# A change to a kernel

A Trainium2 kernel in raw Bass. Each change is traced through the code before it is run; then its result is given, and at the end why.

## The inputs

From the reference program:

~~~python
D_MODEL = 2048
BATCH = 1
SEQ = 512
DEPTH = 1
HEAD_DIM = 128
GDN_HEADS = 8
GDN_WIDTH = GDN_HEADS * HEAD_DIM
GDN_CONV = 4
GDN_CHUNK = 64
MOBA_HEADS = 8
MOBA_WIDTH = MOBA_HEADS * HEAD_DIM
MOBA_BLOCK = 256
MOBA_TOPK = 3
MOBA_QCHUNK = 32
ROPE_THETA = 10000.0
EPS = 1e-6
N_BRANCH = 2
SPLIT_SIZES = [3 * GDN_WIDTH, GDN_WIDTH, GDN_HEADS, GDN_HEADS,
               3 * MOBA_WIDTH, MOBA_WIDTH, N_BRANCH * D_MODEL]
SPLIT_POINTS = [int(s) for s in np.cumsum(SPLIT_SIZES)[:-1]]
IN_COLS = int(sum(SPLIT_SIZES))
kernel_name = "hybrid_gdn_moba_gated_merge"
_drawn_inputs = setup_inputs
def setup_inputs(seed: int = 0) -> dict:
    key = jax.random.key(seed)
    ks = jax.random.split(key, 14)
    f32 = jnp.float32
    x = jax.random.normal(ks[0], (BATCH, SEQ, D_MODEL), f32)
    norm_w = 1.0 + 0.02 * jax.random.normal(ks[1], (DEPTH, D_MODEL), f32)
    w_in = jax.random.normal(ks[2], (DEPTH, D_MODEL, IN_COLS), f32) * D_MODEL ** -0.5
    gdn_conv_w = jax.random.normal(ks[3], (DEPTH, GDN_CONV, 3 * GDN_WIDTH), f32) * GDN_CONV ** -0.5
    gdn_a_log = jnp.log(jax.random.uniform(ks[4], (DEPTH, GDN_HEADS), f32, 1.0, 16.0))
    dt = jnp.exp(jax.random.uniform(ks[5], (DEPTH, GDN_HEADS), f32, np.log(1e-3), np.log(1e-1)))
    gdn_dt_bias = dt + jnp.log(-jnp.expm1(-dt))
    gdn_norm_w = 1.0 + 0.02 * jax.random.normal(ks[6], (DEPTH, HEAD_DIM), f32)
    moba_q_norm_w = 1.0 + 0.02 * jax.random.normal(ks[7], (DEPTH, HEAD_DIM), f32)
    moba_k_norm_w = 1.0 + 0.02 * jax.random.normal(ks[8], (DEPTH, HEAD_DIM), f32)
    w_out_gdn = jax.random.normal(ks[9], (DEPTH, GDN_WIDTH, D_MODEL), f32) * GDN_WIDTH ** -0.5
    w_out_moba = jax.random.normal(ks[10], (DEPTH, MOBA_WIDTH, D_MODEL), f32) * MOBA_WIDTH ** -0.5
    w_o = jax.random.normal(ks[11], (DEPTH, D_MODEL, D_MODEL), f32) * D_MODEL ** -0.5
    return {"x": x, "norm_w": norm_w, "w_in": w_in, "gdn_conv_w": gdn_conv_w,
            "gdn_a_log": gdn_a_log, "gdn_dt_bias": gdn_dt_bias, "gdn_norm_w": gdn_norm_w,
            "moba_q_norm_w": moba_q_norm_w, "moba_k_norm_w": moba_k_norm_w,
            "w_out_gdn": w_out_gdn, "w_out_moba": w_out_moba, "w_o": w_o}
def setup_inputs(seed=0):
    import zlib
    import numpy as np
    out = dict(_drawn_inputs(seed))
    spreads = {}
    factors = {'norm_w': 5.157, 'gdn_norm_w': 8.0, 'moba_q_norm_w': 8.0, 'moba_k_norm_w': 8.0}
    for name, (base, spread) in spreads.items():
        noise = np.random.default_rng([zlib.crc32(name.encode()), seed]).standard_normal(out[name].shape)
        drawn = base * np.exp(spread * noise) if base else spread * noise
        out[name] = __import__('jax').numpy.asarray(drawn.astype(out[name].dtype))
    for name, factor in factors.items():
        out[name] = (out[name] * factor).astype(out[name].dtype)
    return out
~~~

## The kernel

This version passes the check below. Parts that the changes do not touch are left out, as marked.

~~~python
from contextlib import ExitStack
import numpy as np
import concourse.bass as bass
from concourse import mybir
F32 = mybir.dt.float32
F32R = mybir.dt.float32r
ALU = mybir.AluOpType
ACT = mybir.ActivationFunctionType
AX_X = mybir.AxisListType.X
P = 128
D = 2048
T = 512
NT = T // P
KT = D // P
H = 8
W = H * P
EPS = 1e-6
# ... lines 18 to 24 left out
SCALE = float(P) ** -0.5
LNSCALE = float(np.log(SCALE))
STRIPES = (("gk", COL_GDN + W), ("gq", COL_GDN), ("gv", COL_GDN + 2 * W), ("gz", COL_GDN + 3 * W),
# ... lines 28 to 36 left out
(C_ID, C_TRIU, C_DMASK, C_CMASK, C_STRICT, C_M16, C_L32, C_L64) = range(8)
NCONST = 8
(HC_G, HC_CG, HC_B, HC_NB, HC_NBE, HC_KD, HC_GL) = range(7)
NHC = 7
R_CONV, R_GW, R_QW, R_KW = 0, 96, 97, 98
# ... lines 42 to 56 stand in the diff
 p3_done resid x3_loaded out_stored
""".split()
def hybrid_layer(nc, x, norm_w, w_in, gdn_conv_w, gdn_a_log, gdn_dt_bias, gdn_norm_w, moba_q_norm_w,
                 moba_k_norm_w, w_out_gdn, w_out_moba, w_o, consts, rope, out):
    xs = x[0]
# ... lines 62 to 68 left out
    ctx = ExitStack()
    with ctx:
        def sb(name, shape, dt=F32, at=ctx):
            return at.enter_context(nc.sbuf_tensor(name, shape, dt))
        s = {n: ctx.enter_context(nc.semaphore(n)) for n in SEMS}
        bank = [ctx.enter_context(nc.psum_tensor(f"bank{i}", [P, 512], F32)) for i in range(8)]
        PJ = bank[0:2]
        G0, G1, G2 = bank[2:5]
        A0, A1, A2 = bank[5:8]
        h_hi = sb("h_hi", [P, KT, T], F32R)
        h_lo = sb("h_lo", [P, KT, T], F32R)
# ... lines 80 to 87 stand in the diff
        lnscale = sb("lnscale", [P, 1])
        sg = sb("sg", [P, 2, 2, T])
        mgt = sb("mgt", [P, 2, T])
        baT = sg[:4 * H, 0, 0, :]
        ab = mgt[:, 1, P:P + NT * 2 * H].rearrange("p (t c) -> p t c", t=NT)
# ... lines 93 to 95 left out
        area = ExitStack()
        tmp = ExitStack()
        w16 = sb("w16", [P, KT, 2 * H], at=tmp)
        w16s = sb("w16_split", [P, KT, 2, 2 * H], F32R, at=tmp)
        rows = sb("rows", [P, P], at=tmp)
        xt = sb("x_tiles", [P, NT, D], at=tmp)
# ... lines 102 to 115 stand in the diff
        qkT = sb("qkT", [P, T], at=area)
        st = [sb(f"state{i}", [P, P], at=area) for i in range(2)]
        zA = sb("zA", [P, T], at=area)
        hcol = sb("hcol", [P, NHC, NT], at=area)
# ... lines 120 to 126 stand in the diff
        qr = sb("q_rope", [P, T], at=area)
        vT = sb("vT", [P, T], at=area)
        stat = sb("softmax_stats", [P, 4, NT], at=area)
        cst = sb("cst", [P, NCONST, P], at=area)
        area.close()
        late = ExitStack()
        act_raw = sb("act_raw", [P, 2, D], at=ctx)
        o_split = sb("o_split", [P, OCH, 2, 4, T], F32R, at=late)
        late.close()
        x3 = sb("x_residual", [P, NT, 512], at=ctx)
        y3 = sb("out_tiles", [P, NT, 512], at=ctx)
        def o_hi(o):
            return o_split[:, o // 4, 0, o % 4, :]
        def o_lo(o):
# ... lines 141 to 143 left out
        Eg, L2, Yt = w2_, w2_, w2_
        dTs, L4 = w0_, w0_
        Up, U2, XTt = w1_, w1_, w1_
        Ud, U4, vn = w3_, w3_, w3_
        Ld, L8, o1 = w4_, w4_, w4_
        Ln = lm[0]
        probs = [bv, pr1]
        dest = {"gk": rawc["gk"][:, 4:], "gq": rawc["gq"][:, 4:], "gv": rawc["gv"][:, 4:], "gz": zA[:],
                "bk": pt[:, 0, :], "bq": pt[:, 1, :], "bv": bv[:], "bz": zB[:]}
# ... lines 153 to 166 left out
        def _(sp):
# ... lines 168 to 175 left out
            sp.dma_start(w16[:], w_in3[:, :, COL_BETA:COL_BETA + 2 * H]).then_inc(s["w16_loaded"], 16)
# ... lines 177 to 180 left out
            def load(n, slot, src):
                sp.dma_start(raw[slot][:].rearrange("p (k c) -> p k c", k=src.shape[1]), src)\
# ... lines 183 to 192 left out
            for row, src in ((R_CONV, gdn_conv_w[0].rearrange("j (c p) -> (j c) p", p=P)),
                             (R_GW, gdn_norm_w), (R_QW, moba_q_norm_w), (R_KW, moba_k_norm_w)):
                sp.dma_start(rows[row:row + src.shape[0], :], src).then_inc(s["rows_loaded"], 16)
# ... lines 196 to 199 left out
            sp.wait_ge(s["x_T"], 4 * NT)
# ... lines 201 to 231 left out
                    if kc == 1:
                        sp.wait_ge(s["win_done"], N3)
                        sp.wait_ge(s["resid"], eb * NT + (NT + 1))
                        sp.dma_start(x3[:], xs.rearrange("(t p) d -> p t d", p=P)[:, :, bass.ds(eb * 512, 512)])\
                            .then_inc(s["x3_loaded"], 16)
# ... lines 237 to 243 stand in the diff
                part = xt[:, t, X_SPLIT:]
                pool.wait_ge(s["x_rstd"], t + 1)
                pool.tensor_scalar(part, part, rsx[:, t:t + 1], None, ALU.mult).then_inc(s["x_rs"], 1)
                pool.wait_ge(s["x_rs"], t + 1)
                pool.tensor_tensor(part, part, nw[:, X_SPLIT:], ALU.mult).then_inc(s["x_scaled_b"], 1)
            pool.wait_ge(s["ba_mm"], 1)
            for k in ("gk", "gq", "gv"):
                pool.memset(rawc[k][:, 0:4], 0.0).then_inc(s["pads"], 1)
            def head(h, p):
# ... lines 253 to 264 left out
                for c, r in ((0, kr), (1, qr)):
                    pool.wait_ge(s["b_n"], 2 * h + c + 1)
                    pool.wait_ge(s["s_mm"], 4 * h)
                    pool.tensor_tensor(r[:], pt[:, c, :], cos, ALU.mult).then_inc(s["b_cos"], 1)
                pool.wait_ge(s["o_2"], h + 1)
                pool.dma_start(o_dram[bass.ds(h, 1)].rearrange("o p t -> p (o t)"), o1[:]).then_inc(s["o_out"], 16)
# ... lines 271 to 280 left out
            pool.wait_ge(s["o_out"], 16 * H)
# ... lines 282 to 306 left out
        def _(pe):
# ... lines 308 to 333 left out
            def four(ps, lhsT, rhs):
                for t in range(NT):
                    mm = pe.matmul(ps[:, tile4(t)], lhsT[:, tile4(t)], rhs[:, tile4(t)], start=True, stop=True)
                return mm
            def turn(ps, src):
                for t in range(NT):
                    mm = pe.transpose(ps[:, tile4(t)], src[:, tile4(t)], ident)
                return mm
            def cgrow(h):
                pe.wait_ge(s["hcol"], h + 1)
                pe.wait_ge(s["st"], 3 * h)
                for t in range(NT):
# ... lines 346 to 356 stand in the diff
            def kk(h):
                pe.wait_ge(s["cg_eg"], h + 1)
                four(G2, cv["gk"], cv["gk"]).then_inc(s["kk_mm"], 1)
            def qk(h):
                pe.wait_ge(s["norm"], 2 * h + 2)
                four(G1, cv["gk"], cv["gq"]).then_inc(s["qk_mm"], 1)
            def UT(h):
                pe.wait_ge(s["kkd"], h + 1)
                pe.wait_ge(s["kdec"], h + 1)
                turn(G0, Up).then_inc(s["UT_mm"], 1)
# ... lines 367 to 369 left out
            def n1(h):
# ... lines 371 to 373 left out
                four(G0, Ud, Ld)
                four(G1, Ld, Ud).then_inc(s["n1_mm"], 1)
            def n2(h):
# ... lines 377 to 379 left out
                four(G0, U2, L2)
                four(G1, L2, U2)
                four(G2, L2, xa).then_inc(s["n2_mm"], 1)
            def n3(h):
# ... lines 384 to 386 left out
                four(G0, U4, L4)
# ... lines 388 to 392 left out
            def vTs(h):
                pe.wait_ge(s["silu"], 3 * h + 3)
                pe.wait_ge(s["U4"], h + 1)
                turn(G1, cv["gv"]).then_inc(s["vT_mm"], 1)
            def ma(h, k):
                src = (xb, xa, xb)[k]
                if k == 0:
                    pe.wait_ge(s["X8"], h + 1)
                    pe.wait_ge(s["L8"], h + 1)
                    pe.wait_ge(s["vb"], h + 1)
                elif k == 1:
                    pe.wait_ge(s["X"], 3 * h + k)
                if k < 2:
                    pe.wait_ge((s["L32m"], s["L64m"])[k], h + 1)
                    four(G0, lm[k + 1], src)
                    mm = turn(G1, src)
                else:
                    for t in range(NT):
                        a, b = tile4h(t)
                        pe.matmul(G0[:P // 2, b], Ln[P // 2:, a], src[P // 2:, b], start=True, stop=True)
                    for t in range(NT):
                        a, b = tile4h(t)
                        mm = pe.transpose(G1[:P // 2, a], src[:P // 2, a], ident[:P // 2, :P // 2])
# ... lines 416 to 426 left out
            def kS(h, t):
                pe.wait_ge(s["st"], 3 * h + t)
                pe.matmul(G1[:, :P], cv["gk"][:, tile4(t)], st[(t - 1) % 2][:], start=True, stop=True)\
                    .then_inc(s["ks_mm"], 1)
            def vnew(h, t):
                if t == 0:
                    pe.wait_ge(s["vb"], h + 1)
                    pe.wait_ge(s["X"], 3 * h + 3)
                else:
                    pe.wait_ge(s["vbk"], 3 * h + t)
                pe.matmul(G1[:, :P], xb[:, tile4(t)], vb[:, tile4(t)], start=True, stop=True).then_inc(s["vn_mm"], 1)
            def outs_(h, t):
                pe.wait_ge(s["vn"], 4 * h + t + 1)
                if t < NT - 1:
                    pe.wait_ge(s["kdec"], h + 1)
                    pe.matmul(G2[:, :P], kdec[:, tile4(t)], vn[:, tile4(t)], start=True, stop=True)\
                        .then_inc(s["st_mm"], 1)
                if t == 0:
                    pe.wait_ge(s["qkd"], h + 1)
                    pe.wait_ge(s["qdec"], h + 1)
                else:
                    pe.matmul(G0[:, tile4(t)], st[(t - 1) % 2][:], qdec[:, tile4(t)], start=True, stop=False)
# ... lines 449 to 461 stand in the diff
                turn(A2, bv).then_inc(s["bvT_mm"], 1)
            def scores(h, t):
                pe.wait_ge(s["b_rope"], 2 * h + 2)
                if t >= 2:
# ... lines 466 to 469 left out
            def pTs(h, t):
                pe.wait_ge(s["s_norm"], 4 * h + t + 1)
                if t == 0:
                    pe.wait_ge(s["bvT"], h + 1)
                else:
                    pe.wait_ge(s["pT"], 4 * h + t)
                for k in range(t + 1):
                    mm = pe.transpose(A2[:, tile4(k)], probs[t % 2][:, tile4(k)], ident)
                mm.then_inc(s["pT_mm"], 1)
            def pv(h):
                pe.wait_ge(s["pT"], 4 * h + 4)
                for k in range(NT):
                    mm = pe.matmul(A0[:, k * P:], vT[:, tile4(k)], pt[:, k, k * P:],
                                   start=(k == 0), stop=(k == NT - 1))
                mm.then_inc(s["pv_mm"], 1)
            def head(h, p):
                def win(w, a, b):
                    window(h * NW + w, w % 2, a, b)
# ... lines 488 to 506 left out
                else:
                    beta_alpha_T()
                    win(1, 0, 7)
                    cumulate()
# ... lines 511 to 524 stand in the diff
                qk(h)
                win(3, 1, 4)
                n1(h)
                win(3, 4, 7)
                n2(h)
# ... lines 530 to 556 left out
                b_ss(h, 0)
# ... lines 558 to 561 left out
                win(5, 11, 14)
                outs_(h, 1)
                win(5, 14, 16)
                kS(h, 2)
                win(6, 0, 2)
# ... lines 567 to 582 stand in the diff
                tok = slice(half * T // 2, (half + 1) * T // 2)
                for k in range(KT):
                    wk = w16s[:, k, :, :].rearrange("p b c -> p (b c)")
                    pe.matmul(A1[:4 * H, tok], wk, h_hi[:, k, tok], start=(k == 0), stop=False)
                    mm = pe.matmul(A1[:4 * H, tok], wk, h_lo[:, k, tok], start=False, stop=(k == KT - 1))
                return mm
            def beta_alpha_T():
                pe.wait_ge(s["ba_copied"], 1)
                for t in range(NT):
                    mm = pe.transpose(A0[:, t * 4 * H:(t + 1) * 4 * H], baT[:, tile4(t)], ident[:4 * H, :4 * H])
                mm.then_inc(s["ba_T"], 1)
            def cumulate():
                pe.wait_ge(s["consts"], 16)
# ... lines 596 to 602 stand in the diff
                for q in range(4):
                    g = 4 * t + q
                    if q in (0, 3):
                        pe.wait_ge((s["x_scaled_a"], s["x_scaled_b"])[q // 3], t + 1)
                    if g >= 4:
                        pe.wait_ge(s["x_lo"], g - 3)
                    for k in range(4):
                        mm = pe.transpose(xbank[q][:, tile4(k)], xt[:, t, (4 * q + k) * P:(4 * q + k + 1) * P], ident)
                    mm.then_inc(s["x_T"], 1)
# ... lines 612 to 615 left out
            pe.transpose(A2[:, :P], rows[:], ident).then_inc(s["rows_T"], 1)
            pe.wait_ge(s["w16_lo"], 1)
            pe.wait_ge(s["x_lo"], 8)
# ... lines 619 to 622 left out
            pe.wait_ge(s["x_lo"], 16)
            beta_alpha(1).then_inc(s["ba_mm"], 1)
# ... lines 625 to 655 left out
            ybank = ((G0, G1), (A0, A1))
            def y(n, slot, u):
                pe.wait_ge(s["lo_ready"], n + 1)
                for b in range(2):
                    pe.wait_ge(s["act_lo"], 2 * b + 2)
                    ps = ybank[u][b]
                    for k in range(H):
                        c = slice((b * H + k) * P, (b * H + k + 1) * P)
                        o = b * H + k
                        pe.matmul(ps[:], w_hi[slot][:, c], o_hi(o), start=(k == 0), stop=False)
                        pe.matmul(ps[:], w_hi[slot][:, c], o_lo(o), start=False, stop=False)
                        mm = pe.matmul(ps[:], w_lo[slot][:, c], o_hi(o), start=False, stop=(k == H - 1))
# ... lines 668 to 704 left out
        def _(act):
            loaded = (s["raw_loaded0"], s["raw_loaded1"])
            act.preload_act_table_set("natural_log_exp_and_others")
            def split(n, slot, at, halves=None):
# ... lines 709 to 713 left out
                act.activation(w_hi[slot][:], raw[slot][:], ACT.Copy).then_inc(s["hi_ready"], 1)
            def sigmoid(ap, sem, n):
                act.activation(ap, ap, ACT.Exp, scale=-1.0).then_inc(sem, 1)
# ... lines 717 to 719 left out
                act.activation(ap, ap, ACT.Exp, scale=-1.0).then_inc(sem, 1)
            def evac(h, w):
                name = STRIPES[w][0]
                act.wait_ge(s["win_done"], h * NW + w + 1)
                if not (isinstance(h, int) and h == 0):
                    if name in ("gk", "gq"):
                        act.wait_ge(s["norm"], 2 * h + w - 1)
                    elif name == "gv":
                        act.wait_ge(s["silu"], 3 * h)
                    elif name == "gz":
                        act.wait_ge(s["o_2"], h)
                    elif name == "bk":
                        act.wait_ge(s["pv_mm"], h)
                    elif name == "bv":
                        act.wait_ge(s["pT_mm"], 4 * h)
                act.activation(dest[name], PJ[w % 2][:], ACT.Copy).then_inc(s["win_evac"], 1)
# ... lines 736 to 739 left out
                act.activation(dT[:], dT[:], ACT.Exp).then_inc(s["cg_dt"], 1)
            def silu(h, c):
                act.wait_ge(s["clampd"], 3 * h + c + 1)
                sigmoid(rawc[("gk", "gq", "gv")[c]][:, 4:], s["sig"], 9 * h + 3 * c)
            def sq(h, c):
# ... lines 745 to 750 stand in the diff
                act.activation(r, (G0, G1)[c][:], ACT.Ln, bias=eps[:, 0:1]).then_inc(s["rn_ln"], 1)
                act.wait_ge(s["rn_ln"], 2 * h + c + 1)
                if c == 0:
                    act.activation(r, r, ACT.Exp, scale=-0.5).then_inc(s["rn"], 1)
                else:
                    act.activation(r, r, ACT.Exp, scale=-0.5, bias=lnscale[:, 0:1]).then_inc(s["rn"], 1)
            def n1(h):
                act.wait_ge(s["n1_mm"], h + 1)
                act.wait_ge(s["qdec"], h + 1)
                act.activation(L2[:], G0[:], ACT.Copy).then_inc(s["L2"], 1)
            def n2(h):
                act.wait_ge(s["n2_mm"], h + 1)
                act.activation(L4[:], G0[:], ACT.Copy).then_inc(s["L4"], 1)
                act.activation(U4[:], G1[:], ACT.Copy).then_inc(s["U4"], 1)
            def n3(h):
                act.wait_ge(s["n3_mm"], h + 1)
                act.activation(L8[:], G0[:], ACT.Copy).then_inc(s["L8"], 1)
            def ma(h, k):
                act.wait_ge(s["ma_mm"], 3 * h + k + 1)
                if k < 2:
                    act.activation(Yt[:], G0[:], ACT.Copy).then_inc(s["Y"], 1)
                else:
                    act.activation(corner(Yt, 1), corner(G0, 1), ACT.Copy).then_inc(s["Y"], 1)
            def vnew(h, t):
                act.wait_ge(s["vn_mm"], 4 * h + t + 1)
                act.activation(vn[:, tile4(t)], G1[:, :P], ACT.Copy).then_inc(s["vn"], 1)
# ... lines 777 to 782 stand in the diff
                act.wait_ge(s["o_ln"], h + 1)
                act.activation(onorm[:], onorm[:], ACT.Exp, scale=-0.5).then_inc(s["o_rn"], 1)
            def zsig(h, b):
                act.wait_ge(s["zclamp"], 2 * h + b + 1)
                sigmoid(zt[:], s["zsig"], 6 * h + 3 * b)
            def b_sq(h, c):
                act.wait_ge(s["win_evac"], NW * h + 5 + c)
                if c == 0:
                    act.wait_ge(s["pv_mm"], h)
# ... lines 792 to 797 stand in the diff
                act.wait_ge(s["b_ln"], 2 * h + c + 1)
                act.activation(pt[:, 2, :], pt[:, 2, :], ACT.Exp, scale=-0.5).then_inc(s["b_rn"], 1)
            def softmax(h, t):
                act.wait_ge(s["s_nmax"], 4 * h + t + 1)
                if t >= 2:
                    act.wait_ge(s["pT_mm"], 4 * h + t - 1)
                elif t == 0:
                    act.wait_ge(s["bvT_mm"], h + 1)
                n = (t + 1) * P
                act.activation(probs[t % 2][:, :n], (A0, A1)[t % 2][:, :n], ACT.Exp, scale=SCALE,
                               bias=stat[:, 1, t:t + 1], accum_out=stat[:, 2, t:t + 1]).then_inc(s["s_exp"], 1)
            def pTc(h, t):
                act.wait_ge(s["pT_mm"], 4 * h + t + 1)
                act.activation(pt[:, 0:t + 1, tile4(t)],
                               A2[:, :(t + 1) * P].rearrange("p (k c) -> p k c", c=P), ACT.Copy).then_inc(s["pT"], 1)
# ... lines 813 to 819 left out
            def head(h, p):
                if p is not None:
                    evac(p, NW - 1)
                    split_next(h, 0)
                    cgrow(h)
                if p is not None:
# ... lines 826 to 832 left out
                    evac(h, 0)
# ... lines 834 to 836 left out
                    silu(h, 0)
                    sq(h, 0)
                else:
                    evac(h, 0)
                    decay_steps()
                    split_next(h, 1)
                    silu(h, 0)
# ... lines 844 to 846 left out
                evac(h, 1)
                split_next(h, 2)
                rnorm(h, 0)
                silu(h, 1)
                sq(h, 1)
                rnorm(h, 1)
                evac(h, 2)
# ... lines 854 to 856 left out
                silu(h, 2)
                n3(h)
                evac(h, 3)
                split_next(h, 4)
                ma(h, 0)
                zsig(h, 0)
                ma(h, 1)
                ma(h, 2)
                evac(h, 4)
# ... lines 866 to 886 stand in the diff
                    act.wait_ge(s["x_sq"], t)
                act.activation(xsq[:], xt[:, t, :], ACT.Square, accum_out=ssx[:, t:t + 1]).then_inc(s["x_sq"], 1)
                act.wait_ge(s["x_sq"], t + 1)
                act.activation(rsx[:, t:t + 1], ssx[:, t:t + 1], ACT.Ln, scale=1.0 / D, bias=eps[:, 0:1])\
                    .then_inc(s["x_ln"], 1)
                act.wait_ge(s["x_ln"], t + 1)
                act.activation(rsx[:, t:t + 1], rsx[:, t:t + 1], ACT.Exp, scale=-0.5).then_inc(s["x_rstd"], 1)
            def x_hi(t):
                for q in range(4):
                    act.wait_ge(s["x_T"], 4 * t + q + 1)
                    act.activation(h_hi[:, 4 * q:4 * q + 4, tile4(t)], q4((G0, G1, G2, A0)[q]), ACT.Copy)\
                        .then_inc(s["x_hi"], 1)
            x_rstd(0)
            x_rstd(1)
            x_hi(0)
            x_rstd(2)
            x_hi(1)
            act.wait_ge(s["w16_loaded"], 16)
            act.activation(w16s[:, :, 0, :], w16[:], ACT.Copy).then_inc(s["w16_hi"], 1)
            x_rstd(3)
            x_hi(2)
            split(0, 0, 1)
            x_hi(3)
            split(1, 1, 1)
            def decay_steps():
                act.wait_ge(s["ba_step"], 2)
                sigmoid(ba[:, 0], s["ba_step"], 2)
                act.wait_ge(s["ba_step"], 5)
                act.activation(ba[:, 2], ba[:, 1], ACT.Abs).then_inc(s["ba_step"], 1)
                act.wait_ge(s["ba_step"], 6)
                act.activation(ba[:, 2], ba[:, 2], ACT.Exp, scale=-1.0).then_inc(s["ba_step"], 1)
                act.wait_ge(s["ba_step"], 7)
                act.activation(ba[:, 2], ba[:, 2], ACT.Ln, bias=1.0).then_inc(s["ba_step"], 1)
                act.activation(alog, alog, ACT.Exp).then_inc(s["ba_step"], 1)
            def decay_exps():
                act.wait_ge(s["ba_step"], BA_G + 3)
                act.activation(ba[:, 3], ba[:, 3], ACT.Exp).then_inc(s["ba_step"], 1)
                act.activation(ba[:, 4], ba[:, 1], ACT.Exp).then_inc(s["ba_step"], 1)
                act.activation(ba[:, 2], ba[:, 2], ACT.Exp).then_inc(s["ba_step"], 1)
            act.wait_ge(s["ba_mm"], 1)
            act.activation(baT, A1[:4 * H, :], ACT.Copy).then_inc(s["ba_copied"], 1)
# ... lines 928 to 932 left out
            evac(last, NW - 1)
# ... lines 934 to 944 left out
            def act_split(c, dst, count=4):
                act.wait_ge((s["act_loaded0"], s["act_loaded1"])[c % 2], 16 * (c // 2 + 1))
                act.activation(dst.rearrange("p k t -> p (k t)"), act_raw[:, c % 2, :count * T],
                               ACT.Copy).then_inc(s["act_hi"], 1)
# ... lines 949 to 975 left out
            def last_hi(u):
                act.wait_ge(s["mg"], KT - 1 + u)
                act.activation(h_hi[:, KT - 2 + u, :], mgt[:, u, :], ACT.Copy).then_inc(s["last_hi"], 1)
# ... lines 979 to 992 left out
        def _(dve):
            def split(n, slot):
                dve.wait_ge(s["hi_ready"], n + 1)
                dve.tensor_tensor(w_lo[slot][:], raw[slot][:], w_hi[slot][:].bitcast(F32), ALU.subtract)\
# ... lines 997 to 1000 left out
            def cgrow(h):
                dve.wait_ge(s["cgrow_mm"], h + 1)
                dve.wait_ge(s["cg_dts"], h)
                for t in range(NT):
                    dve.scalar_tensor_tensor(dT[:, tile4(t)], G2[:, tile4(t)], hcol[:, HC_CG, t:t + 1],
                                             cst[:, C_DMASK, :], ALU.subtract, ALU.add).then_inc(s["cg_arg"], 1)
            def conv(h, c):
                name, col = (("gk", H), ("gq", 0), ("gv", 2 * H))[c]
                r, y = rawc[name], cv[name]
                dve.wait_ge(s["win_evac"], h * NW + c + 1)
                dve.wait_ge((s["ks_mm"], s["qk_mm"], s["vT_mm"])[c], (3 * h, h, h)[c])
# ... lines 1012 to 1014 left out
                dve.tensor_scalar(y[:], r[:, 4:4 + T], tap(3), None, ALU.mult).then_inc(s["conv"], 1)
                for j in range(3):
                    dve.wait_ge(s["conv"], n + j + 1)
                    dve.scalar_tensor_tensor(y[:], r[:, 1 + j:1 + j + T], tap(j), y[:], ALU.mult, ALU.add)\
                        .then_inc(s["conv"], 1)
                dve.wait_ge(s["conv"], n + 4)
                dve.tensor_scalar(r[:, 4:], y[:], LEAST, None, ALU.max).then_inc(s["clampd"], 1)
            def silu(h, c):
# ... lines 1023 to 1028 stand in the diff
                dve.tensor_tensor(cv[name][:], cv[name][:], rawc[name][:, 4:], ALU.mult).then_inc(s["norm"], 1)
            def kT(h):
                dve.wait_ge(s["kT_mm"], h + 1)
                dve.wait_ge(s["st_mm"], 3 * h)
                dve.tensor_tensor(q4(kdec), q4(G0), hcb(HC_KD), ALU.mult).then_inc(s["kdec"], 1)
# ... lines 1034 to 1038 left out
            def UT(h):
                dve.wait_ge(s["UT_mm"], h + 1)
                dve.wait_ge(s["ma_mm"], 3 * h)
                dve.tensor_tensor(q4(Ln), q4(G0), hcb(HC_NB), ALU.mult).then_inc(s["Ln"], 1)
            def LT(h):
                dve.wait_ge(s["LT_mm"], h + 1)
                dve.wait_ge(s["o_mm"], 4 * h)
                dve.tensor_tensor(q4(Ud), q4(G2), over(cst[:, C_M16, :]), ALU.mult).then_inc(s["Ud"], 1)
                dve.wait_ge(s["o_out"], 16 * h)
# ... lines 1048 to 1050 left out
            def qk(h):
                dve.wait_ge(s["cg_dt"], h + 1)
                dve.wait_ge(s["qk_mm"], h + 1)
                dve.tensor_tensor(qkT[:], G1[:], dT[:], ALU.mult).then_inc(s["qkd"], 1)
                dve.wait_ge(s["cg_eg"], h + 1)
                dve.wait_ge(s["norm"], 2 * h + 2)
                dve.tensor_tensor(qdec[:], cv["gq"][:], Eg[:], ALU.mult).then_inc(s["qdec"], 1)
            def n1(h):
                dve.wait_ge(s["n1_mm"], h + 1)
                dve.tensor_copy(U2[:], G1[:]).then_inc(s["U2"], 1)
            def n2(h):
                dve.wait_ge(s["n2_mm"], h + 1)
                dve.wait_ge(s["X1"], h + 1)
                dve.wait_ge(s["vn_mm"], 4 * h)
# ... lines 1065 to 1073 left out
            def vTs(h):
                dve.wait_ge(s["vT_mm"], h + 1)
                dve.tensor_tensor(q4(vb), q4(G1), hcb(HC_B), ALU.mult).then_inc(s["vb"], 1)
            def ma(h, k):
                dve.wait_ge(s["ma_mm"], 3 * h + k + 1)
                if k < 2:
                    dve.tensor_copy(XTt[:], G1[:]).then_inc(s["XT"], 1)
                else:
                    dve.tensor_copy(corner(XTt, 0), corner(G1, 0)).then_inc(s["XT"], 1)
# ... lines 1083 to 1091 left out
            def kS(h, t):
                dve.wait_ge(s["ks_mm"], 3 * h + t)
                dve.wait_ge(s["vb"], h + 1)
                dve.scalar_tensor_tensor(vb[:, tile4(t)], G1[:, :P], hcol[:, HC_NBE, t:t + 1], vb[:, tile4(t)],
                                         ALU.mult, ALU.add).then_inc(s["vbk"], 1)
            def state(h, t):
                dve.wait_ge(s["st_mm"], 3 * h + t + 1)
                if t == 0:
                    dve.tensor_copy(st[0][:], G2[:, :P]).then_inc(s["st"], 1)
                else:
# ... lines 1102 to 1107 stand in the diff
                    .then_inc(s["o_1"], 1)
                dve.wait_ge(s["o_1"], h + 1)
                dve.wait_ge(s["zs"], 2 * h + 1)
                dve.tensor_tensor(o1[:], o1[:], zA[:], ALU.mult).then_inc(s["o_2"], 1)
            def zclamp(h, b):
                dve.wait_ge(s["win_evac"], h * NW + (4, 8)[b])
                dve.tensor_scalar(zt[:], (zA, zB)[b][:], LEAST, None, ALU.max).then_inc(s["zclamp"], 1)
            def zmul(h, b):
# ... lines 1116 to 1121 stand in the diff
                lo, hi = slice(0, P // 2), slice(P // 2, P)
                dve.wait_ge(s["b_rn"], 2 * h + c + 1)
                dve.scalar_tensor_tensor(x_, x_, chan[:, w:w + 1], pt[:, 2, :], ALU.mult, ALU.mult)\
                    .then_inc(s["b_n"], 1)
                dve.wait_ge(s["b_n"], 2 * h + c + 1)
# ... lines 1127 to 1129 left out
                dve.tensor_tensor(pt[lo, 3, :], pt[hi, c, :], cossin[hi, 1, :], ALU.mult).then_inc(s["b_sinlo"], 1)
                dve.tensor_tensor(pt[hi, 3, :], pt[lo, c, :], cossin[lo, 1, :], ALU.mult).then_inc(s["b_sinhi"], 1)
                dve.wait_ge(s["b_sinlo"], 2 * h + c + 1)
                dve.wait_ge(s["b_sinhi"], 2 * h + c + 1)
                dve.wait_ge(s["b_cos"], 2 * h + c + 1)
                dve.tensor_tensor(r[:], r[:], pt[:, 3, :], ALU.add).then_inc(s["b_rope"], 1)
            def bvTs(h):
                dve.wait_ge(s["bvT_mm"], h + 1)
                dve.wait_ge(s["pv_mm"], h)
                dve.tensor_copy(vT[:], A2[:]).then_inc(s["bvT"], 1)
            def softmax_max(h, t):
                ps = (A0, A1)[t % 2]
                dve.wait_ge(s["s_mm"], 4 * h + t + 1)
                dve.tensor_tensor(ps[:, tile4(t)], ps[:, tile4(t)], cst[:, C_CMASK, :], ALU.add)\
                    .then_inc(s["s_mask"], 1)
                dve.wait_ge(s["s_mask"], 4 * h + t + 1)
                dve.tensor_reduce(stat[:, 0, t:t + 1], ps[:, :(t + 1) * P], AX_X, ALU.max).then_inc(s["s_max"], 1)
# ... lines 1147 to 1159 left out
            def head(h, p):
                n = h * NW
                if p is None:
                    decays()
                    dve.wait_ge(s["pads"], 3)
                    conv(h, 0)
# ... lines 1166 to 1171 stand in the diff
                else:
                    columns(h)
                    split(n + 1, 1)
                    cgrow(h)
                    softmax_max(p, 0)
# ... lines 1177 to 1181 left out
                    softmax_norm(p, 1)
                    softmax_max(p, 3)
                    softmax_norm(p, 2)
                    softmax_norm(p, 3)
                    conv(h, 0)
# ... lines 1187 to 1198 stand in the diff
                qk(h)
                split(n + 4, 0)
                n1(h)
                conv(h, 2)
                n2(h)
                silu(h, 2)
# ... lines 1205 to 1209 left out
                split(n + 5, 1)
                zmul(h, 0)
                mb(h, 0)
                ma(h, 1)
                mb(h, 1)
# ... lines 1215 to 1220 stand in the diff
                state(h, 1)
# ... lines 1222 to 1229 stand in the diff
            dve.sem_inc(s["resid"], NT + 1)
            dve.wait_ge(s["nw_loaded"], 16)
            def x_scale(t):
                dve.wait_ge(s["x_rstd"], t + 1)
                dve.scalar_tensor_tensor(xt[:, t, :X_SPLIT], xt[:, t, :X_SPLIT], rsx[:, t:t + 1],
                                         nw[:, :X_SPLIT], ALU.mult, ALU.mult).then_inc(s["x_scaled_a"], 1)
            def x_lo(t):
                for q in range(4):
                    dve.wait_ge(s["x_hi"], 4 * t + q + 1)
                    dve.tensor_tensor(h_lo[:, 4 * q:4 * q + 4, tile4(t)], q4((G0, G1, G2, A0)[q]),
                                      h_hi[:, 4 * q:4 * q + 4, tile4(t)].bitcast(F32), ALU.subtract)\
                        .then_inc(s["x_lo"], 1)
            x_scale(0)
            x_scale(1)
            x_lo(0)
            x_scale(2)
            x_lo(1)
            dve.wait_ge(s["w16_hi"], 1)
            dve.tensor_tensor(w16s[:, :, 1, :], w16[:], w16s[:, :, 0, :].bitcast(F32), ALU.subtract).then_inc(s["w16_lo"], 1)
            x_scale(3)
            x_lo(2)
            dve.wait_ge(s["rows_T"], 1)
            dve.tensor_copy(chan[:], A2[:, :P]).then_inc(s["rows_ready"], 1)
            split(0, 0)
            x_lo(3)
            split(1, 1)
            dve.wait_ge(s["rows_ready"], 1)
            def decays():
                dve.wait_ge(s["ba_T"], 1)
                dve.wait_ge(s["ab_loaded"], 32)
                parts = A0[:, :NT * 4 * H].rearrange("p (t b c) -> p t b c", t=NT, b=2)
                dve.tensor_copy(ab, parts[:, :, 0, :]).then_inc(s["ab_sum"], 1)
                dve.wait_ge(s["ab_sum"], 1)
                dve.tensor_tensor(ab, ab, parts[:, :, 1, :], ALU.add).then_inc(s["ab_sum"], 1)
                dve.wait_ge(s["ab_sum"], 2)
                dve.tensor_scalar(ba[:, 0], ab[:, :, 0:H], LEAST, None, ALU.max).then_inc(s["ba_step"], 1)
                dve.tensor_tensor(ba[:, 1], ab[:, :, H:2 * H], dtb.unsqueeze(1).broadcast_to([P, NT, H]), ALU.add)\
                    .then_inc(s["ba_step"], 1)
                dve.wait_ge(s["ba_step"], 9)
                dve.scalar_tensor_tensor(ba[:, 3], ba[:, 1], 0.0, ba[:, 2], ALU.max, ALU.add)\
                    .then_inc(s["ba_step"], 1)
                dve.wait_ge(s["ba_step"], 10)
                dve.scalar_tensor_tensor(ba[:, 5], ba[:, 3], -1.0, alog.unsqueeze(1).broadcast_to([P, NT, H]),
                                         ALU.mult, ALU.mult).then_inc(s["ba_step"], 1)
            def cumulated():
                dve.wait_ge(s["cg_mm"], 1)
                cg = A2[:, :NT * H].rearrange("p (t h) -> p t h", t=NT)
                gl = A2[:, NT * H:2 * NT * H].rearrange("p (t h) -> p t h", t=NT)
                dve.tensor_copy(ba[:, 1], cg).then_inc(s["ba_step"], 1)
                dve.tensor_copy(ba[:, 2], gl).then_inc(s["ba_step"], 1)
                dve.wait_ge(s["ba_step"], 13)
                dve.tensor_tensor(ba[:, 3], ba[:, 2], ba[:, 1], ALU.subtract).then_inc(s["ba_step"], 1)
            def head_columns():
                dve.wait_ge(s["ba_step"], 17)
                dve.tensor_tensor(ba[:, 4], ba[:, 4], ba[:, 0], ALU.mult).then_inc(s["ba_step"], 1)
                dve.wait_ge(s["ba_step"], 18)
                for kind, b in ((HC_G, 5), (HC_CG, 1), (HC_B, 0), (HC_KD, 3), (HC_GL, 2)):
                    dve.tensor_copy(hc[:, :, kind, :], ba[:, b].rearrange("p t h -> p h t")).then_inc(s["hc_set"], 1)
                for kind, b in ((HC_NB, 0), (HC_NBE, 4)):
                    dve.tensor_scalar(hc[:, :, kind, :], ba[:, b].rearrange("p t h -> p h t"), -1.0, None, ALU.mult)\
                        .then_inc(s["hc_set"], 1)
                dve.wait_ge(s["hc_set"], NHC)
# ... lines 1292 to 1297 left out
            def act_split(c, src, dst, count=4):
                dve.wait_ge(s["act_hi"], c + 1)
                dve.tensor_tensor(dst.rearrange("p k t -> p (k t)"), act_raw[:, c % 2, :count * T],
                                  src.rearrange("p k t -> p (k t)").bitcast(F32), ALU.subtract)\
                    .then_inc(s["act_lo"], 1)
            def merge(n, u, j):
                dve.wait_ge(s["win_done"], n + 1)
                dve.wait_ge(s["g_sig"], 6 * j + 6)
                a, b = ((G0, G1), (A0, A1))[u]
# ... lines 1307 to 1348 left out
            def last_lo(u):
                dve.wait_ge(s["last_hi"], u + 1)
                dve.tensor_tensor(h_lo[:, KT - 2 + u, :], mgt[:, u, :], h_hi[:, KT - 2 + u, :].bitcast(F32),
                                  ALU.subtract).then_inc(s["last_lo"], 1)
# ... lines 1353 to 1395 left out
def kernel(**inputs):
# ... lines 1397 to 1403 left out
    for name, a in arrays.items():
        args.append(nc.dram_tensor(name, a.shape, mybir.dt.from_np(a.dtype), kind="ExternalInput").ap())
# ... lines 1406 to 1409 left out
~~~

## The check

Each version is built for the chip and then run in the instruction-level simulator with its race detector on. The run must end, and the outputs must be finite and agree with the reference within bounds. A version can fail by a data race, a semaphore race, a deadlock, NaN or inf, wrong values, a read of memory that it has not written, or a refusal by the build. The simulator fills memory that was never written with NaN and refuses most reads of bytes that still belong to an earlier tile. The race detector takes semaphore waits and drains, with what follows from them, as order. Queue order serves between TensorE's matmuls and transposes, except in the row-tile case below; on another engine it does not order a compute instruction's write after an earlier compute instruction's read, whatever the distance. It also counts as data races, when nothing orders them, two engines on one PSUM bank and 32-partition quadrant, reads included; two matmuls from different row tiles of one tiling mode into one bank and quadrant; and two Pool instructions in which different Q7 cores both read or both write the same 16 partitions, the cores being counted from each operand's start partition. A wait on an engine's compute instruction covers its earlier compute instructions. Most reads of SBUF or PSUM bytes last written under another tensor's name are refused, padding included.

## Change 1, to the kernel above

~~~diff
--- before.py
+++ after.py
@@ -42,15 +42,15 @@
 SEMS = """
  ident_loaded consts rope_loaded nw_loaded rows_loaded rows_set rows_T rows_ready ab_loaded
  x_loaded0 x_loaded1 x_loaded2 x_loaded3 x_sq x_ln x_rstd x_rs x_scaled_a x_scaled_b
- x_T x_hi x_lo w16_loaded w16_hi w16_lo ba_mm ba_copied ba_T ab_sum ba_step cg_mm hc_set ones_set pads
+ x_T x_hi x_lo w16_loaded w16_hi w16_lo ba_mm ba_copied ba_T ab_sum ba_step cg_mm hc_set ones_set ones_r pads
  raw_loaded0 raw_loaded1 y_loaded0 y_loaded1 hi_ready lo_ready win_done win_evac
  hcol cgrow_mm cg_arg cg_eg cg_dt cg_dts
- conv clampd sig silu sqd ss_mm rn_ln rn norm
+ conv clampd sig silu sqd sq_hi sq_lo ss_mm rn_ln rn norm
  kT_mm kdec kk_mm kkd qk_mm qkd qdec UT_mm Ln LT_mm Ud Ld X1 L32m L64m
  n1_mm L2 U2 n2_mm X2 L4 U4 n3_mm X4 L8 n4_mm X8 ma_mm Y XT mb_mm X
- vT_mm vb ks_mm vbk vn_mm vn st_mm st o_mm o_sq o_ss o_ln o_rn o_1 o_2 o_out
+ vT_mm vb ks_mm vbk vn_mm vn st_mm st o_mm o_sq o_hi o_lo o_ss o_ln o_rn o_1 o_2 o_out
  zclamp zsig zs
- b_sq b_ss b_ln b_rn b_n b_cos b_sinlo b_sinhi b_rope bvT_mm bvT
+ b_sq b_hi b_lo b_ss b_ln b_rn b_n b_cos b_sinlo b_sinhi b_rope bvT_mm bvT
  s_mm s_mask s_max s_nmax s_exp s_rec s_norm pT_mm pT pv_mm ob ob_out
  g_evac g_sig ya yb mg mg_out
  act_loaded0 act_loaded1 act_hi act_lo last_hi last_lo
@@ -80,8 +80,9 @@
         raw = [sb(f"w_raw{i}", [P, D]) for i in range(2)]
         w_hi = [sb(f"w_hi{i}", [P, D], F32R) for i in range(2)]
         w_lo = [sb(f"w_lo{i}", [P, D], F32R) for i in range(2)]
-        ones = sb("ones", [P, P])
-        mean = sb("mean", [P, P])
+        ones_f = sb("ones_f", [P, P])
+        ones = sb("ones", [P, P], F32R)
+        mean = sb("mean", [P, P], F32R)
         chan = sb("chan", [P, P])
         hc = sb("hc", [P, H, NHC, NT])
         eps = sb("eps", [P, 1])
@@ -102,14 +103,23 @@
         nw = sb("norm_w_rows", [P, D], at=tmp)
         xsq = sb("x_square", [P, D], at=tmp)
         tmp.close()
-        rawc = {k: sb(f"raw_{k}", [P, T + 4], at=area) for k in ("gk", "gq", "gv")}
+        def sb_both(name, shape):
+            rounded = ExitStack()
+            r = sb(name + "_r", shape, F32R, at=rounded)
+            rounded.close()
+            return sb(name, shape, at=area), r
+        rawc, rawc_r = {}, {}
+        for k in ("gk", "gq", "gv"):
+            rawc[k], rawc_r[k] = sb_both(f"raw_{k}", [P, T + 4])
         cv = {k: sb(f"conv_{k}", [P, T], at=area) for k in ("gk", "gq", "gv")}
         dT = sb("decayT", [P, T], at=area)
-        w0_, w1_, w2_, w3_, w4_ = [sb(f"work{i}", [P, T], at=area) for i in range(5)]
+        w0_ = sb("work0", [P, T], at=area)
+        w1_, w1_r = sb_both("work1", [P, T])
+        w2_, w3_, w4_ = [sb(f"work{i}", [P, T], at=area) for i in range(2, 5)]
         xa = sb("inv_a", [P, T], at=area)
         xb = sb("inv_b", [P, T], at=area)
         lm = [sb(f"lower{i}", [P, T], at=area) for i in range(3)]
-        onorm = sb("out_norm", [P, T], at=area)
+        onorm, onorm_r = sb_both("out_norm", [P, T])
         kdec = sb("k_decay", [P, T], at=area)
         vb = sb("v_beta", [P, T], at=area)
         qdec = sb("q_decay", [P, T], at=area)
@@ -120,7 +130,7 @@
         cossin = sb("cossin", [P, 2, T], at=area)
         zB = sb("zB", [P, T], at=area)
         zt = sb("z_tmp", [P, T], at=area)
-        pt = sb("pt", [P, 4, T], at=area)
+        pt, pt_r = sb_both("pt", [P, 4, T])
         bv = sb("bv", [P, T], at=area)
         pr1 = sb("probs1", [P, T], at=area)
         kr = sb("k_rope", [P, T], at=area)
@@ -237,7 +247,7 @@
         @block.gpsimd
         def _(pool):
             pool.memset(rows[:], 0.0).then_inc(s["rows_set"], 1)
-            for tile, value in ((ones, 1.0), (mean, 1.0 / P), (eps, EPS), (lnscale, LNSCALE)):
+            for tile, value in ((ones_f, 1.0), (eps, EPS), (lnscale, LNSCALE)):
                 pool.memset(tile[:], value).then_inc(s["ones_set"], 1)
             pool.wait_ge(s["nw_loaded"], 16)
             for t in range(NT):
@@ -346,11 +356,13 @@
                     mm = pe.matmul(G2[:, tile4(t)], hcol[:, HC_G, t:t + 1].broadcast_to([P, P]), triu,
                                    start=True, stop=True)
                 mm.then_inc(s["cgrow_mm"], 1)
+            def channel_sum(ps, factor, hi, lo):
+                pe.matmul(ps[:], factor[:], hi, start=True, stop=False)
+                return pe.matmul(ps[:], factor[:], lo, start=False, stop=True)
             def ss(h, c):
-                pe.wait_ge(s["sqd"], 2 * h + c + 1)
+                pe.wait_ge(s["sq_lo"], 2 * h + c + 1)
                 pe.wait_ge((s["o_1"], s["o_ln"])[c], h)
-                pe.matmul((G0, G1)[c][:], ones[:], rawc[("gk", "gq")[c]][:, 4:], start=True, stop=True)\
-                    .then_inc(s["ss_mm"], 1)
+                channel_sum((G0, G1)[c], ones, onorm_r[:], rawc_r[("gk", "gq")[c]][:, 4:]).then_inc(s["ss_mm"], 1)
             def kT(h):
                 pe.wait_ge(s["norm"], 2 * h + 1)
                 turn(G0, cv["gk"]).then_inc(s["kT_mm"], 1)
@@ -449,13 +461,13 @@
                 pe.matmul(G0[:, tile4(t)], vn[:, tile4(t)], qkT[:, tile4(t)], start=(t == 0), stop=True)\
                     .then_inc(s["o_mm"], 1)
             def gnorm(h):
-                pe.wait_ge(s["o_sq"], h + 1)
-                pe.matmul(G1[:], mean[:], onorm[:], start=True, stop=True).then_inc(s["o_ss"], 1)
+                pe.wait_ge(s["o_lo"], h + 1)
+                channel_sum(G1, mean, w1_r[:], onorm_r[:]).then_inc(s["o_ss"], 1)
             def b_ss(h, c):
-                pe.wait_ge(s["b_sq"], 2 * h + c + 1)
+                pe.wait_ge(s["b_lo"], 2 * h + c + 1)
                 if c == 0:
                     pe.wait_ge(s["pT"], 4 * h)
-                pe.matmul(A2[:], mean[:], pt[:, 2, :], start=True, stop=True).then_inc(s["b_ss"], 1)
+                channel_sum(A2, mean, pt_r[:, 3, :], pt_r[:, 2, :]).then_inc(s["b_ss"], 1)
             def bvTs(h):
                 pe.wait_ge(s["win_evac"], NW * h + 7)
                 pe.wait_ge(s["b_ln"], 2 * h + 2)
@@ -511,14 +523,16 @@
                     win(1, 7, 14)
                     cgrow(h)
                     win(1, 14, 16)
+                win(2, 0, 3)
                 ss(h, 0)
-                win(2, 0, 6)
+                win(2, 3, 9)
                 kT(h)
                 kk(h)
-                win(2, 6, 11)
+                win(2, 9, 12)
+                UT(h)
+                win(2, 12, 14)
                 ss(h, 1)
-                UT(h)
-                win(2, 11, 15)
+                win(2, 14, 15)
                 LT(h)
                 win(2, 15, 16)
                 win(3, 0, 1)
@@ -567,16 +581,17 @@
                 vnew(h, 2)
                 win(6, 2, 4)
                 outs_(h, 2)
-                b_ss(h, 1)
                 win(6, 4, 7)
                 kS(h, 3)
+                b_ss(h, 1)
                 win(6, 7, 10)
                 vnew(h, 3)
                 win(6, 10, 13)
                 outs_(h, 3)
                 win(6, 13, 16)
+                win(7, 0, 1)
                 gnorm(h)
-                win(7, 0, 4)
+                win(7, 1, 4)
                 bvTs(h)
                 win(7, 4, 16)
             def beta_alpha(half):
@@ -596,7 +611,7 @@
                 pe.wait_ge(s["ba_step"], BA_G)
                 g = mgt[:, 0, 5 * NT * H:6 * NT * H]
                 pe.matmul(A2[:, :NT * H], triu, g, start=True, stop=True)
-                pe.matmul(A2[:, NT * H:2 * NT * H], ones[:], g, start=True, stop=True).then_inc(s["cg_mm"], 1)
+                pe.matmul(A2[:, NT * H:2 * NT * H], ones_f[:], g, start=True, stop=True).then_inc(s["cg_mm"], 1)
             pe.wait_ge(s["ident_loaded"], 16)
             xbank = (G0, G1, G2, A0)
             def x_turn(t):
@@ -745,6 +760,12 @@
                 k = ("gk", "gq")[c]
                 act.wait_ge(s["silu"], 3 * h + c + 1)
                 act.activation(rawc[k][:, 4:], cv[k][:], ACT.Square).then_inc(s["sqd"], 1)
+                if c == 0:
+                    act.wait_ge(s["o_1"], h)
+                else:
+                    act.wait_ge(s["ss_mm"], 2 * h + 1)
+                act.wait_ge(s["sqd"], 2 * h + c + 1)
+                act.activation(onorm_r[:], rawc[k][:, 4:], ACT.Copy).then_inc(s["sq_hi"], 1)
             def rnorm(h, c):
                 r = rawc[("gk", "gq")[c]][:, 4:]
                 act.wait_ge(s["ss_mm"], 2 * h + c + 1)
@@ -777,6 +798,8 @@
             def gnorm_sq(h):
                 act.wait_ge(s["o_mm"], 4 * h + 4)
                 act.activation(onorm[:], G0[:], ACT.Square).then_inc(s["o_sq"], 1)
+                act.wait_ge(s["o_sq"], h + 1)
+                act.activation(w1_r[:], onorm[:], ACT.Copy).then_inc(s["o_hi"], 1)
             def gnorm(h):
                 act.wait_ge(s["o_ss"], h + 1)
                 act.activation(onorm[:], G1[:], ACT.Ln, bias=eps[:, 0:1]).then_inc(s["o_ln"], 1)
@@ -792,6 +815,11 @@
                 else:
                     act.wait_ge(s["b_n"], 2 * h + 1)
                 act.activation(pt[:, 2, :], pt[:, c, :], ACT.Square).then_inc(s["b_sq"], 1)
+            def b_hi(h, c):
+                act.wait_ge(s["b_sq"], 2 * h + c + 1)
+                if c == 1:
+                    act.wait_ge(s["b_rope"], 2 * h + 1)
+                act.activation(pt_r[:, 3, :], pt[:, 2, :], ACT.Copy).then_inc(s["b_hi"], 1)
             def b_rn(h, c):
                 act.wait_ge(s["b_ss"], 2 * h + c + 1)
                 act.activation(pt[:, 2, :], A2[:], ACT.Ln, bias=eps[:, 0:1]).then_inc(s["b_ln"], 1)
@@ -866,21 +894,25 @@
                 split_next(h, 5)
                 b_sq(h, 0)
                 vnew(h, 0)
+                b_hi(h, 0)
                 b_rn(h, 0)
                 vnew(h, 1)
                 evac(h, 5)
                 vnew(h, 2)
                 split_next(h, 6)
                 b_sq(h, 1)
+                b_hi(h, 1)
                 b_rn(h, 1)
                 vnew(h, 3)
                 if p is not None:
                     act.wait_ge(s["ob_out"], 16 * h)
                 gnorm_sq(h)
+                evac(h, 6)
                 gnorm(h)
-                evac(h, 6)
                 split_next(h, 7)
-            act.wait_ge(s["ones_set"], 4)
+            act.wait_ge(s["ones_set"], 3)
+            act.activation(ones[:], ones_f[:], ACT.Copy).then_inc(s["ones_r"], 1)
+            act.activation(mean[:], ones_f[:], ACT.Copy, scale=1.0 / P).then_inc(s["ones_r"], 1)
             def x_rstd(t):
                 act.wait_ge((s["x_loaded0"], s["x_loaded1"], s["x_loaded2"], s["x_loaded3"])[t], 16)
                 if t > 0:
@@ -1023,6 +1055,10 @@
                 name = ("gk", "gq", "gv")[c]
                 dve.wait_ge(s["sig"], 9 * h + 3 * c + 3)
                 dve.tensor_tensor(cv[name][:], cv[name][:], rawc[name][:, 4:], ALU.mult).then_inc(s["silu"], 1)
+            def sq_lo(h, c):
+                k = ("gk", "gq")[c]
+                dve.wait_ge(s["sq_hi"], 2 * h + c + 1)
+                dve.tensor_tensor(rawc_r[k][:, 4:], rawc[k][:, 4:], onorm_r[:].bitcast(F32), ALU.subtract).then_inc(s["sq_lo"], 1)
             def norm(h, c):
                 name = ("gk", "gq")[c]
                 dve.wait_ge(s["rn"], 2 * h + c + 1)
@@ -1102,6 +1138,9 @@
                     dve.wait_ge(s["st"], 3 * h + t)
                     dve.scalar_tensor_tensor(st[t % 2][:], st[(t - 1) % 2][:], hcol[:, HC_GL, t:t + 1], G2[:, :P],
                                              ALU.mult, ALU.add).then_inc(s["st"], 1)
+            def o_lo_(h):
+                dve.wait_ge(s["o_hi"], h + 1)
+                dve.tensor_tensor(onorm_r[:], onorm[:], w1_r[:].bitcast(F32), ALU.subtract).then_inc(s["o_lo"], 1)
             def gnorm(h):
                 dve.wait_ge(s["o_rn"], h + 1)
                 dve.scalar_tensor_tensor(o1[:], G0[:], chan[:, R_GW:R_GW + 1], onorm[:], ALU.mult, ALU.mult)\
@@ -1116,6 +1155,10 @@
                 z = (zA, zB)[b]
                 dve.wait_ge(s["zsig"], 6 * h + 3 * b + 3)
                 dve.tensor_tensor(z[:], z[:], zt[:], ALU.mult).then_inc(s["zs"], 1)
+            def b_lo(h, c):
+                dve.wait_ge(s["b_hi"], 2 * h + c + 1)
+                dve.tensor_tensor(pt_r[:, 2, :], pt[:, 2, :], pt_r[:, 3, :].bitcast(F32), ALU.subtract)\
+                    .then_inc(s["b_lo"], 1)
             def b_norm(h, c):
                 r, w = ((kr, R_KW), (qr, R_QW))[c]
                 x_ = pt[:, c, :]
@@ -1166,6 +1209,7 @@
                     cumulated()
                     silu(h, 0)
                     head_columns()
+                    sq_lo(h, 0)
                     columns(h)
                     cgrow(h)
                     split(n + 2, 0)
@@ -1187,12 +1231,14 @@
                     split(n + 2, 0)
                     silu(h, 0)
                     attn_out(p)
+                    sq_lo(h, 0)
                 conv(h, 1)
                 norm(h, 0)
                 split(n + 3, 1)
                 kT(h)
                 silu(h, 1)
                 kk(h)
+                sq_lo(h, 1)
                 UT(h)
                 norm(h, 1)
                 LT(h)
@@ -1215,6 +1261,7 @@
                 ma(h, 2)
                 mb(h, 2)
                 split(n + 6, 0)
+                b_lo(h, 0)
                 state(h, 0)
                 kS(h, 1)
                 b_norm(h, 0)
@@ -1222,8 +1269,10 @@
                 kS(h, 2)
                 state(h, 2)
                 split(n + 7, 1)
+                b_lo(h, 1)
                 kS(h, 3)
                 b_norm(h, 1)
+                o_lo_(h)
                 gnorm(h)
                 split(n + 8, 0)
                 bvTs(h)
~~~

### Trace

1. The diff in order.
- SEMS gains `ones_r`, `sq_hi`, `sq_lo`, `o_hi`, `o_lo`, `b_hi`, `b_lo`.
- `ones` and `mean` become F32R; `ones_f` (fp32) is added.
- `sb_both` gives `raw_g*`, `work1`, `out_norm` and `pt` an F32R twin at the same bytes.
- Pool memsets three tiles instead of four.
- PE: `channel_sum` makes two matmuls in `ss`, `gnorm`, `b_ss`; `win` slices, `UT`, `ss(h, 1)`, `b_ss(h, 1)` and `gnorm` move; `cumulate` uses `ones_f`.
- ACT: hi copies in `sq`, `gnorm_sq`, `b_hi`; `evac(h, 6)` moves before `gnorm`; ACT builds `ones` and `mean`.
- DVE: `sq_lo`, `o_lo_`, `b_lo` and their places in `head`.

2. Space. The twins open and close before the real tensor is allocated, so `area` does not grow; only `ones_f` adds 512 bytes. Permanent: h_hi/h_lo 65536, raw/w_hi/w_lo 49152, four [P,P] tiles 2048, hc 896, eps and lnscale about 64, sg 8192, mgt 4096: 129984. `area` sums to 79072. The other overlay is larger: act_raw 16384 plus o_split, with OCH read as 4 from `o // 4` over 16 values, 65536: 81920. The sum is 211904. The Trainium skill gives about 208 KiB usable. The remaining 900 or so bytes must hold whatever left-out lines 93 to 95 allocate; `ab` and `g` are views of `mgt`, so only small tiles are plausible. No overflow is shown.

3. Legality. Every matmul in `channel_sum` has F32R on both sides, N=512, one bank, start on the first and stop on the second. All F32R bytes are written through F32R outputs: ACT Copy for hi, DVE subtract for lo. The Trainium skill lets `first_mm` overwrite and the next matmul accumulate, so ps = factor.T·hi + factor.T·lo. `mean` is 1.0/128, exact. `cumulate` pairs fp32 `ones_f` with fp32 `g`. The arithmetic agrees with the old sum closely.

4. Constants. Pool raises `ones_set` to 3 and ACT waits 3. PE never waits `ones_r`. Could `ss(0, 0)` read `ones` early? PE waits `sq_lo` ≥ 1, raised by DVE after `sq_hi` ≥ 1, raised by ACT after its two constant copies. `cumulate` waits `ba_step` at BA_G, which also includes ACT steps that follow the `ones_set` wait. Ordered.

5. Names. `raw_gk`: Square writes `rawc`; `sq_lo` reads it and writes `rawc_r`; PE reads `rawc_r`; `rnorm` writes `rawc` with Ln before `norm` reads it. Columns 0:4 keep the pool's writes, as the twin touches `4:` only. `onorm_r` is written by `sq`, read by DVE and PE; `gnorm_sq` rewrites it as `onorm`, `o_lo_` as `onorm_r` for PE, `gnorm` as `onorm` for DVE. `pt_r[:, 3]` is written by `b_hi` and rewritten as `pt` by the sin products before the rope add; `pt_r[:, 2]` by `b_lo`, rewritten as `pt` by `b_rn`. `w1_r` is read only after its ACT write. Each read matches its last writer.

6. `sq` hazards. c=0: `wait_ge(s["o_1"], h)` covers DVE's read of `onorm` for the preceding head. c=1: `ss_mm` ≥ 2h+1 covers PE's read and, through `sq_lo`, DVE's. At h=0 the first write to `out_norm` now comes sooner. It lies at area bytes 34912 to 36960, over the end of `xt` (3584 to 36352) and the first 152 columns of `nw`. Those readers are ACT's own Squares (`x_sq` awaited), Pool and DVE scaling, and PE transposes; x_scaled_a/b feed `x_T`, and ACT waited `x_T` 16 in `x_hi(3)`. Closed.

7. `w1`. ACT writes it after `o_mm` 4h+4, which PE raises after its `XTt` reads. The next head's DVE write to `Up` follows DVE `gnorm`, whose `o_rn` wait comes after `o_ss`. Both old readers are covered.

8. `pt` plane 3. `b_hi(h, 0)` follows `b_sq`'s `pv_mm` ≥ h, so PE has read the old probabilities. `b_hi(h, 1)` waits `b_rope` ≥ 2h+1, the last read of plane 3 for c=0. DVE's sin writes come after `b_rn`, hence after `b_ss`. A2: `b_ss(h, 1)` waits `b_lo`, from `b_hi(h, 1)`, which ACT issues after its awaited `b_ln` read. No conflict.

9. Deadlock over the tail, first trip h=0 and last h=7 alike. DVE `b_lo(h, 0)` needs ACT's `b_hi`, behind `vnew(h, 0)`, so PE's vnew 0 must precede `b_ss(h, 0)`; that stretch is left out. DVE state 1 needs outs 1, ACT vnew 1, after `b_rn(h, 0)`: met. ACT `b_hi(h, 1)` needs b_norm 0: earlier on DVE. PE `kS(h, 3)` needs state 2, ahead of `b_lo(h, 1)`; PE vnew 3 needs DVE kS 3, after `b_lo`. PE `gnorm` needs `o_lo_`, after b_norm 1, after `b_rn(h, 1)`, after `b_ss(h, 1)`. `win(7, 0, 1)` needs split n+7 and evac 5, both earlier. `evac(h, 6)` needs only window 6. No cycle.

10. Deadlock over the start. UT now precedes ss 1: `kkd` and `kdec` come from DVE kk and kT, both before `sq_lo(h, 1)`; `sq(h, 1)` needs only ss 0. UT writes G0, ss 1 writes G1, whose old reader is covered by `o_ln`. For h>0, `sq_lo(h, 0)` follows `attn_out(p)`, and PE's attention for p stands ahead of window 2. `win(2, 0, 3)` needs split n+2, issued before `sq_lo`.

11. For h=0, DVE runs `head_columns`, `sq_lo`, `columns`, `cgrow`, split n+2. ACT's matching lines 844 to 846 are left out. With decay_exps and sq ahead of ACT `cgrow`, the chain runs: silu feeds sq, sq_hi feeds sq_lo, then hcol, cgrow_mm, cg_arg. With `cgrow` ahead of `sq`, ACT would wait `cg_arg` behind DVE's wait on `sq_hi`. The printed lines do not show that order, so this stays a risk, not a finding.

12. No printed line gives a fault. The riskiest new access is the early write of `onorm_r` over `xt` and `nw`, closed by ACT's `x_T` waits; the residual risks are the unseen ACT order at head 0 and the tight space. The forecast is a pass.

Verdict before the run: it passes the check (chance of passing: 79 in 100).

### Result

The version passed the check.

## Why change 1 passed

A near version read memory that it had not written, or went out of bounds:

~~~text
RuntimeError: Attempt to read data for sbuf tensor out_norm (id: 51) accessed memory that's potentially conflicting with
  - out_norm_r (line 72, 
~~~

From that version to this one:

~~~diff
--- before.py
+++ after.py
@@ -1059,5 +1059,5 @@
                 k = ("gk", "gq")[c]
                 dve.wait_ge(s["sq_hi"], 2 * h + c + 1)
-                dve.tensor_tensor(rawc_r[k][:, 4:], rawc[k][:, 4:], onorm[:], ALU.subtract).then_inc(s["sq_lo"], 1)
+                dve.tensor_tensor(rawc_r[k][:, 4:], rawc[k][:, 4:], onorm_r[:].bitcast(F32), ALU.subtract).then_inc(s["sq_lo"], 1)
             def norm(h, c):
                 name = ("gk", "gq")[c]
@@ -1141,5 +1141,5 @@
             def o_lo_(h):
                 dve.wait_ge(s["o_hi"], h + 1)
-                dve.tensor_tensor(onorm_r[:], onorm[:], w1_[:], ALU.subtract).then_inc(s["o_lo"], 1)
+                dve.tensor_tensor(onorm_r[:], onorm[:], w1_r[:].bitcast(F32), ALU.subtract).then_inc(s["o_lo"], 1)
             def gnorm(h):
                 dve.wait_ge(s["o_rn"], h + 1)
@@ -1158,5 +1158,5 @@
             def b_lo(h, c):
                 dve.wait_ge(s["b_hi"], 2 * h + c + 1)
-                dve.tensor_tensor(pt_r[:, 2, :], pt[:, 2, :], pt[:, 3, :], ALU.subtract)\
+                dve.tensor_tensor(pt_r[:, 2, :], pt[:, 2, :], pt_r[:, 3, :].bitcast(F32), ALU.subtract)\
                     .then_inc(s["b_lo"], 1)
             def b_norm(h, c):
~~~

The place most easily broken is the DVE subtraction that forms each low part. The high part is written by ACT under a twin's name: `act.activation(onorm_r[:], rawc[k][:, 4:], ACT.Copy)`. The twin `out_norm_r` shares its bytes with `out_norm`, because `sb_both` closes `rounded` before it allocates the second tensor. The rule comes from the check's text: most reads of SBUF or PSUM bytes last written under another tensor's name are refused.

This version reads `onorm_r[:].bitcast(F32)` in `sq_lo`, so the reading name is the name last written, while the operand is still taken as fp32. `o_lo_` does the same with `w1_r[:].bitcast(F32)`, and `b_lo` with `pt_r[:, 3, :].bitcast(F32)`.

The near version read `onorm[:]`, `w1_[:]` and `pt[:, 3, :]` there. Its message, a read of `out_norm` conflicting with `out_norm_r`, fits the `sq_lo` line: likely head 0's first `sq_lo`, where `onorm_r` had just been written and `onorm` not yet. The `w1_` and `pt` reads break the same rule, but no message for them is printed.

Order is held separately: `sq_lo` waits on `sq_hi`, PE waits on `sq_lo`, and `rnorm` rewrites `rawc` under its own name before `norm` reads it.

On a chip. No chip run of this version is shown, and a pass in the simulator leaves that open.

The trace in hindsight. The forecast was right. Step 5 decided it: "Each read matches its last writer" is the property that the near version lacked, though the step does not quote the bitcast operands.

Two statements are false as worded, though the conclusions drawn from them hold. Step 9 says that `evac(h, 6)` needs only window 6. That window is `bv`, as the wait in PE's `bvTs` shows, and for h > 0 its `evac` also waits `pT_mm` at 4h, which belongs to the preceding head. Step 10 says that `sq(h, 1)` needs only ss 0. It also waits `silu` at 3h + 2, which DVE raises after its `kT(h)`, and PE's `kT` stands ahead of `ss(h, 1)`. The order in step 10's last sentence, split n+2 before `sq_lo`, holds for h > 0 only; at head 0 it is the reverse, as step 11 lists it.

Recounted: the lines printed above and in the diff give 79072 bytes for `area`, as step 2 says. Step 2 read OCH as 4 and could not see lines 93 to 95; the build's success settles that the space suffices.

Steps 9 and 11 rested on left-out lines: PE's order before `b_ss(h, 0)` and ACT's order at head 0. The run ended, which settles both doubts about deadlock for this build. The near version's fault is absent here.

To carry over. When a change gives one SBUF region two tensor names for two dtypes, check for every read that its name is the one under which those bytes were last written, and that a bitcast of that name supplies the other dtype.
